# A change to a kernel

A Trainium2 kernel in raw Bass. Each change is traced through the code before it is run; then its result is given, and at the end why.

## The inputs

From the reference program:

~~~python
D_MODEL = 1024
BATCH = 1
SEQ = 256
DEPTH = 1
DEC_BATCH = 8
DEC_SEQ = 4
PAST_LEN = 2048
PAGE_SIZE = 128
POOL_WINDOWS = (2, 4, 8, 16)
POOL_GROUPS = len(POOL_WINDOWS)
POOL_GROUP_DIM = 128
POOL_DIM = POOL_GROUPS * POOL_GROUP_DIM
POOL_BUF = max(POOL_WINDOWS) - 1
N_HEADS = 8
HEAD_DK = 128
HEAD_DV = 128
QK_DIM = N_HEADS * HEAD_DK
V_DIM = N_HEADS * HEAD_DV
CONV_WIDTH = 4
CONV_DIM = 2 * QK_DIM + V_DIM
DELTA_CHUNK = 64
N_GROUPS = 4
EXPERTS_PER_GROUP = 8
N_EXPERTS = N_GROUPS * EXPERTS_PER_GROUP
TOP_K = 2
D_EXPERT = 256
IN_DIM = POOL_DIM + CONV_DIM + 2 * N_HEADS + V_DIM + 2 * D_MODEL
SPLITS = [int(s) for s in np.cumsum([POOL_DIM, CONV_DIM, N_HEADS, N_HEADS, V_DIM, D_MODEL])]
EPS = 1e-6
kernel_name = 'hybrid_pool_gdn_hmoe_step'
_drawn_inputs = setup_inputs
def setup_inputs(seed: int = 0) -> dict:
    key = jax.random.key(seed)
    ks = jax.random.split(key, 28)
    f32 = jnp.float32
    L = DEPTH
    def nrm(k, shape, scale):
        return jax.random.normal(k, shape, f32) * scale
    dt = jax.random.uniform(ks[11], (L, N_HEADS), f32, 0.001, 0.1)
    return {
        'x_prompt': nrm(ks[0], (BATCH, SEQ, D_MODEL), 1.0),
        'x_sample': nrm(ks[1], (DEC_BATCH, DEC_SEQ, D_MODEL), 1.0),
        'cache_pool': nrm(ks[2], (L, DEC_BATCH, POOL_BUF, POOL_DIM), 1.0),
        'cache_conv': nrm(ks[3], (L, DEC_BATCH, CONV_WIDTH - 1, CONV_DIM), 1.0),
        'state_delta': nrm(ks[4], (L, DEC_BATCH, N_HEADS, HEAD_DK, HEAD_DV), 0.3),
        'norm1_w': 1.0 + nrm(ks[5], (L, D_MODEL), 0.02),
        'w_in': nrm(ks[6], (L, D_MODEL, IN_DIM), D_MODEL ** -0.5),
        'w_pool': nrm(ks[7], (L, POOL_GROUPS, POOL_GROUP_DIM, POOL_GROUP_DIM), POOL_GROUP_DIM ** -0.5),
        'pool_scale': 1.0 + nrm(ks[8], (L, POOL_DIM), 0.1),
        'w_conv': nrm(ks[9], (L, CONV_WIDTH, CONV_DIM), CONV_WIDTH ** -0.5),
        'a_log': jnp.log(jax.random.uniform(ks[10], (L, N_HEADS), f32, 1.0, 16.0)),
        'dt_bias': jnp.log(jnp.expm1(dt)),
        'o_norm_w': 1.0 + nrm(ks[12], (L, HEAD_DV), 0.02),
        'w_branch_pool': nrm(ks[13], (L, POOL_DIM, D_MODEL), POOL_DIM ** -0.5),
        'w_branch_delta': nrm(ks[14], (L, V_DIM, D_MODEL), V_DIM ** -0.5),
        'w_out': nrm(ks[15], (L, D_MODEL, D_MODEL), D_MODEL ** -0.5),
        'norm2_w': 1.0 + nrm(ks[16], (L, D_MODEL), 0.02),
        'w_router_group': nrm(ks[17], (L, D_MODEL, N_GROUPS), D_MODEL ** -0.5),
        'b_router_group': nrm(ks[18], (L, N_GROUPS), 0.01),
        'w_router_expert': nrm(ks[19], (L, D_MODEL, N_GROUPS, EXPERTS_PER_GROUP), D_MODEL ** -0.5),
        'b_router_expert': nrm(ks[20], (L, N_GROUPS, EXPERTS_PER_GROUP), 0.01),
        'w_gate': nrm(ks[21], (L, N_EXPERTS, D_MODEL, D_EXPERT), D_MODEL ** -0.5),
        'w_up': nrm(ks[22], (L, N_EXPERTS, D_MODEL, D_EXPERT), D_MODEL ** -0.5),
        'w_down': nrm(ks[23], (L, N_EXPERTS, D_EXPERT, D_MODEL), D_EXPERT ** -0.5),
        'final_norm_w': 1.0 + nrm(ks[24], (D_MODEL,), 0.02),
    }
def setup_inputs(seed=0):
    import zlib
    import numpy as np
    out = dict(_drawn_inputs(seed))
    spreads = {}
    factors = {'b_router_expert': 5.374, 'final_norm_w': 2.856}
    for name, (base, spread) in spreads.items():
        noise = np.random.default_rng([zlib.crc32(name.encode()), seed]).standard_normal(out[name].shape)
        drawn = base * np.exp(spread * noise) if base else spread * noise
        out[name] = __import__('jax').numpy.asarray(drawn.astype(out[name].dtype))
    for name, factor in factors.items():
        out[name] = (out[name] * factor).astype(out[name].dtype)
    return out
~~~

## The kernel

This version passes the check below. Parts that the changes do not touch are left out, as marked.

~~~python
from contextlib import ExitStack
import concourse.bass as bass
from concourse import mybir
F32 = mybir.dt.float32
I32 = mybir.dt.int32
U32 = mybir.dt.uint32
ALU = mybir.AluOpType
ACT = mybir.ActivationFunctionType
AX = mybir.AxisListType
P = 128
D = 1024
KD = D // P
TP = 256
BD, TD = 8, 4
TS = BD * TD
T = TP + TS
TILES = [P, P, TS]
NT = len(TILES)
H = 8
DK = 128
NG = 4
PBUF = 15
CW = 4
NQKV = 3 * H
# ... lines 25 to 39 left out
EPS = 1e-6
SLOT = 8 * 256
RA = 6
# ... lines 43 to 48 left out
ARENA = 50560
CE = CW - 1 + TP
EW = CE + BD * (CW - 1 + TD)
PE0 = PBUF + TP
# ... lines 53 to 55 left out
RAWN = EW - RAWC
LEAD_GATES = 9
Z_AHEAD = 2
LATE_GATES = range(N_GATE + LEAD_GATES, N_PROJ)
# ... lines 60 to 68 stand in the diff
EVEN_GATES, ODD_GATES = (8, 9, 11, 12), (2, 3, 4, 5)
UPS, DOWNS = (13, 14, 15, 6), (7, 10, 0, 1)
N_SLOTS = 16
WO_STEPS = [(2, None)] + [(t, j) for t in range(2) for j in range(WO_ITEMS)]
LAST_STEP = len(WO_STEPS) - 1
ORDER = (2, 0, 1)
LOGIT_BANK, RANK_BANK = {2: 6, 0: 7, 1: 6}, {2: 6, 0: 7, 1: 7}
ROW_BANK = (5, 6, 7, 2)
PIECES = [(0, 0), (1, 0), (0, 1), (1, 1), (2, None)]
NY = len(PIECES)
PEEL = 2
FIRST_TURNS, TURN = 1 + NT + 2, 1 + 2 + 1 + NT
def hybrid_step(nc, x_prompt, x_sample, cache_pool, cache_conv, state_delta, norm1_w, w_in, w_pool,
# ... lines 82 to 84 left out
                new_delta_prompt, new_pool_sample, new_conv_sample, new_delta_sample):
    x_rows = [x_prompt[0, 0:P, :], x_prompt[0, P:TP, :], x_sample.rearrange("b t d -> (b t) d")]
    y_rows = [y_prompt[0, 0:P, :], y_prompt[0, P:TP, :], y_sample.rearrange("b t d -> (b t) d")]
    def dram(name, shape, dt=F32):
        return nc.dram_tensor(name, shape, dt, kind="Internal").ap()
# ... lines 90 to 96 left out
    with ExitStack() as ctx:
        def sb(name, shape, dt=F32):
# ... lines 99 to 101 left out
        ps = [ctx.enter_context(nc.psum_tensor(f"ps{i}", [P, 512], F32)) for i in range(8)]
        arena = sb("arena", [P, ARENA])
# ... lines 104 to 113 left out
        X = low.take(2 * H * P)
        XT = low.take(2 * H * P).rearrange("p (g i) -> p g i", i=P)
        aqT = low.take(2 * H * P).rearrange("p (g i) -> p g i", i=P)
# ... lines 117 to 123 left out
        St = X[:, 2 * 4 * P:2 * H * P].rearrange("p (h v) -> p h v", h=H)
# ... lines 125 to 128 left out
        qkvT = high.take(NQKV * T).rearrange("p (c t) -> p c t", c=NQKV)
        zT = high.take(H * T).rearrange("p (c t) -> p c t", c=H)
        gT = high.take(2 * KD * T).rearrange("p (c t) -> p c t", c=2 * KD)
        xt = gT.rearrange("p c t -> p (c t)")[:, 0:NT * D].rearrange("p (n d) -> p n d", n=NT)
        work0 = high.at
# ... lines 134 to 140 left out
        at = T * 9 + 4 * 32
# ... lines 142 to 150 left out
        oTok = hT.rearrange("p k t -> p (k t)")[:, 0:2 * D].rearrange("p (n d) -> p n d", n=2)
        ypT = high.take(NG * T).rearrange("p (g t) -> p g t", g=NG)
        cT = rows_d.rearrange("p r h i -> p (r h i)")[:, 0:NQKV * BD * (CW - 1)].rearrange("p (c r) -> p c r", c=NQKV)
        pcT = rbd_room[:, 0:NG * BD * PBUF].rearrange("p (c r) -> p c r", c=NG)
        RB = high.take(3 * TP).rearrange("p (r t) -> p r t", r=3)
# ... lines 156 to 159 left out
        smallT = high.take(P)
# ... lines 161 to 166 left out
        rb_room = RB.rearrange("p r t -> p (r t)")
        rb_room4 = arena[:, small_at - P - TP - 3 * TP:small_at - P]
        wpool = rb_room[:, P:P + NG * P].rearrange("p (g d) -> p g d", g=NG)
        wab = rb_room[:, P + NG * P:P + NG * P + KD * 2 * H].rearrange("p (k n) -> p k n", k=KD)
        wk = Cut(work0)
        Xd = wk.take(256)
        And = wk.take(256)
        prod = wk.take(256)
        room = wk.take(3 * H * TS)
        rbd = room[0:TS].rearrange("p (g r j i) -> p g r j i", g=SET, r=3, j=2)
        def quads(v):
            return v.rearrange("p (j e) -> p j e", j=2)
        Rq, oq, tmpq = [quads(room[:, 2 * P * i:2 * P * i + 2 * P]) for i in range(3)]
        Dq, aqq, Nq, tq, IAq, N2q, TTq = [quads(wk.take(2 * TS)) for _ in range(7)]
        kq, vnq = quads(wk.take(2 * P)), quads(wk.take(2 * P))
        vx = rb_room4.rearrange("p (b e) -> p b e", b=BD)
        zb = X.rearrange("p (g r n) -> p g r n", g=SET, r=2)
        zb_at = RA * SLOT + 2 * H * P
        assert wk.at <= work1, (wk.at, work1)
        eye4_16 = eye4[:, 0:2 * H]
        def by_tile(v, n):
            return v.rearrange("p (g c) -> p g c", c=n)
        Xc, Yt = by_tile(X[:, 0:2 * H * TILE], TILE), by_tile(X[:, 6 * H * TILE:8 * H * TILE], TILE)
# ... lines 190 to 200 stand in the diff
            n = 1
            for d in dims:
                n *= d
            v = sc[:, scat[0]:scat[0] + n]
# ... lines 205 to 209 left out
        ss1, rs1 = scal(NT), scal(NT)
        ab = scal(NT, 2 * H)
        beta, g_ = scal(NT, H), scal(NT, H)
        t1, t2, t3, t4 = scal(NT, H), scal(NT, H), scal(NT, H), scal(NT, H)
        Gc, Gl = scal(NT, H), scal(NT, H)
        rqk = scal(NT, 2 * H)
        rq, rk = rqk[:, :, 0:H], rqk[:, :, H:2 * H]
        brk, nber, kds, eGl = scal(NT, H), scal(NT, H), scal(NT, H), scal(NT, H)
        nGc = scal(NT, H)
# ... lines 219 to 222 left out
        oss, orr = scal(NT, H), scal(NT, H)
# ... lines 224 to 275 left out
        state = [v if i < 2 else (v.rearrange("p r h i -> p (r h i)") if i == 2 else v).rearrange("p (b v) -> p b v", b=BD)
# ... lines 277 to 298 left out
        S = Sems()
# ... lines 300 to 316 left out
        def _(sp):
            for n in ORDER:
                sp.dma_start(xt[0:TILES[n], n, :], x_rows[n]).then_inc(X_IN[n], 16)
            sp.dma_start(wab, w_in[0, :, AB_C:Z_C].rearrange("(k p) n -> p k n", p=P)).then_inc(S["misc_in"], 16)
            def diagonal_blocks():
                sp.wait_ge(S["prep_done"], H)
                sp.dma_start(a_image, AT.rearrange("p g i -> p (g i)")).then_inc(S["diag"], 16)
                sp.wait_ge(S["diag"], 16 * 2)
# ... lines 325 to 327 left out
                sp.wait_ge(S["sub_done"], 1)
                for m in range(8):
                    to = x_image[16 * m:16 * m + 16, :].rearrange("i (g c) -> g i c", c=TILE)
                    sp.dma_start(to[:, :, 16 * (m % 2):16 * (m % 2) + 16],
                                 Xd[16 * m:16 * m + 16, :].rearrange("g (i c) -> g i c", i=16)).then_inc(S["diag"], 16)
                sp.wait_ge(S["diag"], 16 * 18)
                sp.wait_ge(S["sd_pe"], 2)
                sp.dma_start(X[:, 0:2 * H * TILE], x_image).then_inc(S["diag"], 16)
            for i in range(A_ITEMS):
                if i >= RA:
                    s, v = item_read(i - RA)
                    sp.wait_ge(s, v)
                to = slots[i % RA]
# ... lines 341 to 351 left out
                sp.dma_start(to.rearrange("p (k n) -> p k n", n=src.shape[2]), src).then_inc(ring_in[i % RA], 16)
                if i == RA + 15:
                    sp.wait_ge(S["memsets"], 1)
                    sp.dma_start(x_image, X[:, 0:2 * H * TILE]).then_inc(S["diag"], 16)
                if i == DIAG_AT:
                    diagonal_blocks()
            def part_load(w, table, e, s):
                src = table[0, e] if isinstance(e, int) else table[0, bass.ds(e, 1)].rearrange("e a b -> (e a) b")
                a = src.shape[0] // P
                sp.dma_start(slots[s].rearrange("p (a n) -> p a n", a=a),
                             src.rearrange("(p a) n -> p a n", a=a)).then_inc(ring_in[s], 16)
            def gates(q, first, u):
                sp.wait_ge(S["m_gate"], q - 1)
                for e, s in enumerate(ODD_GATES if u else EVEN_GATES):
                    part_load(q, w_gate, first + e, s)
            def ups_downs(q, first):
                sp.wait_ge(S["m_up"], q)
                for e, s in enumerate(UPS):
                    part_load(q, w_up, first + e, s)
# ... lines 371 to 377 stand in the diff
            sp.wait_ge(S["bd_dve"], KD)
            for e, s in enumerate(UPS):
                part_load(0, w_up, e, s)
            for e, s in enumerate(DOWNS):
                if s == 7:
                    sp.wait_ge(S["out_dma"], 32)
                if s < RA:
                    held, v = item_read(max(i for i in range(A_ITEMS) if i % RA == s))
                    sp.wait_ge(held, v)
                part_load(0, w_down, e, s)
            for e, s in enumerate(ODD_GATES):
                held, v = item_read(max(i for i in range(A_ITEMS) if i % RA == s))
                sp.wait_ge(held, v)
# ... lines 391 to 398 left out
            sp.wait_ge(S["route"], 1)
            end = sp.value_load(more_i[0:1, 0:1], min_val=0, max_val=MORE_MAX) + QUADS // 2
# ... lines 401 to 403 left out
            for n in range(2):
                sp.wait_ge(S["fin_y"], 1 + n)
                sp.dma_start(y_rows[n], x2[:, n, :]).then_inc(S["yout"], 16)
            sp.wait_ge(S["fin_y"], 3)
            for j in range(4):
                sp.dma_start(y_rows[2][:, 256 * j:256 * j + 256], x2s[TS * j:TS * j + TS, :]).then_inc(S["yout"], 16)
            sp.wait_ge(S["yout"], 16 * 6)
        @block.gpsimd
        def _(pool):
            chain = [0]
            def link(ins):
                chain[0] += 1
                ins.then_inc(S["pool_chain"], 1)
                pool.wait_ge(S["pool_chain"], chain[0])
# ... lines 418 to 493 left out
            def spread(v, m, n):
                return v.unsqueeze(2).to_broadcast([m, v.shape[1], n])
            pool.wait_ge(S["conv"], NQKV)
            pool.wait_ge(S["wp_pe"], NG)
            def row_masks():
                for i, v in enumerate((g_, brk, rqk[:, :, 0:H])):
                    mask = U4[:, :] if i == 0 else ident[0:TS, 0:TS]
                    by_set = v[0:TS, 2, :].rearrange("p (j g) -> p g j", g=SET)
                    nc.gpsimd.tensor_tensor(rbd[:, :, i], mask.unsqueeze(1).unsqueeze(1).to_broadcast([TS, SET, 2, TS]),
                                            by_set.unsqueeze(3).to_broadcast([TS, SET, 2, TS]), ALU.mult).then_inc(S["decrb"], 1)
            def own_columns(j):
                for g in range(SET):
                    for i, c in enumerate((SET * j + g, H + SET * j + g)):
                        at = zb_at + (2 * g + i) * BD * TS
                        to = arena[:, at:at + BD * (TS + TD)].rearrange("p (b n) -> p b n", b=BD)[:, :, 0:TD]
# ... lines 509 to 512 left out
            for h in range(H):
# ... lines 514 to 524 left out
                if h == 2:
                    nc.gpsimd.memset(XT, 0.0).then_inc(S["memsets"], 1)
# ... lines 527 to 531 left out
            for h in range(H):
                nc.gpsimd.tensor_tensor(state[h], state[h], eGd[:, h, :].unsqueeze(2).to_broadcast([P, BD, P]),
                                        ALU.mult).then_inc(S["sd_mul"], 1)
            pool.wait_ge(S["sd_out"], 16 * H)
            fill(strU[:, :], P, [[1, P]], -1, -1, ALU.is_ge)
            link(nc.gpsimd.iota(column_no[:, :], pattern=[[1, P]], base=0, channel_multiplier=0,
                                allow_small_or_imprecise_dtypes=True))
            link(nc.gpsimd.memset(same_tok[:, :], 0.0))
            for shift in range(-P + TS, P, TS):
                link(nc.gpsimd.affine_select(out=same_tok[:, :], in_=same_tok[:, :], compare_op=ALU.not_equal, fill=1.0,
# ... lines 542 to 548 stand in the diff
                pool.wait_ge(S["wo_dve"], n + 1)
                if t == 2:
                    for g in range(4):
                        own = slice(TS * g, TS * g + TS)
                        ins = nc.gpsimd.tensor_tensor(x2d[own, :, own], x2s[own, :].rearrange("p (q k) -> p k q", k=KD),
                                                      n2bs[own, :].rearrange("p (q k) -> p k q", k=KD), ALU.mult)
# ... lines 555 to 558 left out
                else:
                    cols = slice(256 * j, 256 * j + 256)
# ... lines 561 to 563 left out
            for k in range(4):
                v = cf[:, :, k:k + 1] if k < 2 else w12[:, :, k - 2:k - 1]
                for t, m in enumerate(TILES):
# ... lines 567 to 570 left out
        def _(act):
            chain = [0]
            def link(ins):
                chain[0] += 1
                ins.then_inc(S["act_chain"], 1)
                act.wait_ge(S["act_chain"], chain[0])
# ... lines 577 to 584 left out
            def load_states(j):
                for h in range(SET * j, SET * j + SET):
                    act.dma_start(state[h], state_delta[0, :, h].rearrange("b k v -> k b v")).then_inc(S[f"s_in{j}"], 16)
            act.wait_ge(S["xn"], 1)
            nc.scalar.activation(t4[:, 0, 0:1], t4[:, 0, 0:1], ACT.Sqrt)
            def x_square(t):
                m = TILES[t]
                act.wait_ge(X_IN[t], 16)
                nc.scalar.activation(stage[0:m, D * t:D * t + D], xt[0:m, t, :], ACT.Square,
                                     accum_out=ss1[0:m, t:t + 1]).then_inc(S["sq_sum"], 1)
            def x_root(t):
                act.wait_ge(S["mean_sq"], ORDER.index(t) + 1)
                nc.scalar.activation(rs1[0:TILES[t], t:t + 1], rs1[0:TILES[t], t:t + 1], ACT.Sqrt).then_inc(S["root"], 1)
# ... lines 598 to 690 left out
            def pool_rows(g):
                act.wait_ge(S["wp_pe"], g + 1)
                nc.scalar.activation(ypT[:, g, :], ps[7][:, 0:T], ACT.Copy,
                                     scale=smallT[:, 104 + g:105 + g]).then_inc(S["wp_ev"], 1)
# ... lines 695 to 698 left out
            nc.scalar.activation(stage[0:PBUF, 0:512], ps[2][0:PBUF, :], ACT.Copy).then_inc(S["newp_ev"], 1)
            nc.scalar.activation(stage[0:TS, 512:1024], ps[6][0:TS, :], ACT.Copy).then_inc(S["newp_ev"], 1)
# ... lines 701 to 725 left out
            def inner_copies():
                act.wait_ge(S["merge"], 1)
                act.wait_ge(S["memsets"], 4)
                for i in range(2):
                    own = slice(TILE * i, TILE * i + TILE)
                    nc.scalar.activation(X64[own, :, own], Xc[own], ACT.Copy).then_inc(S["xt_ev"], 1)
            def y_middle():
                act.wait_ge(S["y_pe"], 2)
                for i in (3, 1):
                    own = slice(TILE * i, TILE * i + TILE)
                    nc.scalar.activation(flat(Yt[own]), ps[2][own, :], ACT.Copy).then_inc(S["y_ev"], 1)
            def y_outer():
                act.wait_ge(S["y_pe"], 3)
                nc.scalar.activation(flat(Y64[:, 0:H]), ps[2][HALF:P, :], ACT.Copy).then_inc(S["y_ev"], 1)
            def outer_back():
                act.wait_ge(S["xx_pe"], 3)
                nc.scalar.activation(XT[0:HALF, 0:H, HALF:P], by_tile(ps[3][0:HALF, :], HALF), ACT.Copy,
                                     scale=-1.0).then_inc(S["merge"], 1)
            for i, chained in enumerate((None, inner_copies, y_middle, None, y_outer, outer_back, None)):
                if i != 1 and chained:
                    chained()
                evac(LATE_GATES[i])
                if i == 1:
# ... lines 749 to 787 stand in the diff
                act.dma_start(x2s[TS * j:TS * j + TS, :], x_rows[2][:, 256 * j:256 * j + 256]).then_inc(S["x_in"], 16)
            def norm_rows(full_to, packed_to, w, done):
                act.dma_start(full_to, w.partition_broadcast(P)).then_inc(S[done], 16)
                for j in range(4):
# ... lines 792 to 794 left out
            def step_square(n):
# ... lines 796 to 798 left out
                nc.scalar.activation(xgT_room[:, 256 * (n % 8):256 * (n % 8) + 256], src, ACT.Square,
                                     accum_out=oss[:, t, 0 if t == 2 else j:(0 if t == 2 else j) + 1]).then_inc(S["wo_sq"], 1)
            def flip_evac(n):
                t, j = WO_STEPS[n]
                act.wait_ge(S["h2_t"], n + 1)
                if t == 2:
                    nc.scalar.activation(h2T[:, :, TP:T].rearrange("p (g c) t -> p c g t", c=2),
                                         ps[2][:, 0:256].rearrange("p (c g t) -> p c g t", c=2, g=4), ACT.Copy).then_inc(S["h2_ev"], 1)
                else:
                    nc.scalar.activation(h2T[:, 2 * j:2 * j + 2, P * t:P * t + P],
                                         ps[2 + n % 2][:, 0:256].rearrange("p (c t) -> p c t", c=2), ACT.Copy).then_inc(S["h2_ev"], 1)
            def root(t):
                act.wait_ge(S["z_dve"], 2 * ORDER.index(t) + 1)
                nc.scalar.activation(rs1[:, t:t + 1], rs1[:, t:t + 1], ACT.Sqrt).then_inc(S["z_root"], 1)
            def scale_rows(t):
# ... lines 814 to 817 left out
                nc.scalar.activation(v, v, ACT.Copy, scale=rs1[:, t:t + 1]).then_inc(S["xp"], 1)
# ... lines 819 to 841 left out
            def rows_in(q, u):
                act.wait_ge(S["m_g1"], q + 1)
                wait_from(S["m_up"], q - 1)
                nc.scalar.activation(xgT[u][:, 4:8, :].rearrange("p k t -> p (k t)"), ps[1][:, :],
                                     ACT.Copy).then_inc(S["m_xg1"], 1)
# ... lines 847 to 873 left out
            for j, (t, half) in enumerate(PIECES):
# ... lines 875 to 877 left out
                to = lead[:, t:t + 1] if half == 0 else tail_sq[:, t:t + 1]
                nc.scalar.activation(dn[:, 0:n] if t == 2 else xgT_room[:, n * j:n * j + n], src, ACT.Square,
                                     accum_out=to).then_inc(S["wo_sq"], 1)
# ... lines 881 to 886 left out
        def _(pe):
            mm = nc.tensor.matmul
            def flip(out, in_, m):
                return nc.tensor.transpose(out, in_, ident[0:m, 0:m])
# ... lines 891 to 924 left out
            def squares(j):
# ... lines 926 to 1018 left out
            QUAD = [slice(TS * g, TS * g + TS) for g in range(SET)]
# ... lines 1020 to 1078 left out
            TILES_AT = [slice(TILE * i, TILE * i + TILE) for i in range(4)]
# ... lines 1080 to 1082 left out
            def state_unit(u):
# ... lines 1084 to 1089 left out
                for i in range(2):
                    own = QUAD[2 * p + i]
# ... lines 1092 to 1112 left out
            def middle_y(k):
                if k == BESIDE:
                    pe.wait_ge(S["merge"], 1)
# ... lines 1116 to 1121 left out
            def middle_xx(k):
                if k == BESIDE:
                    pe.wait_ge(S["y_ev"], 3)
                    pe.wait_ge(S["merge"], 5)
                for g in share(k):
                    for a, b_ in ((0, 1), (2, 3)):
                        own = TILES_AT[b_]
                        mm(ps[4][TILES_AT[a], TILE * g:TILE * g + TILE], Yt[own, g, :], XT[own, g, own], start=True, stop=True)
                    own = TILES_AT[1]
                    last = mm(ps[3][own, TILE * g:TILE * g + TILE], XT[own, g, own], Yt[own, g, :], start=True, stop=True)
                if k == KD - 1:
                    last.then_inc(S["xx_pe"], 1)
            def outer_y(k):
                if k == BESIDE:
                    pe.wait_ge(S["merge"], 6)
# ... lines 1137 to 1142 left out
            def outer_xx(k):
                if k == BESIDE:
                    pe.wait_ge(S["merge"], 8)
                    pe.wait_ge(S["y_ev"], N_YEV)
                for g in share(k):
                    last = mm(ps[3 + g // H][0:HALF, HALF * (g % H):HALF * (g % H) + HALF], Y64[:, g, :], XT[HALF:P, g, HALF:P],
                              start=True, stop=True)
                if k == KD - 1:
                    last.then_inc(S["xx_pe"], 1)
            for i, chained in enumerate((inner_y, inner_xx, middle_y, middle_xx, outer_y, outer_xx, None)):
                proj(LATE_GATES[i], chained)
# ... lines 1154 to 1192 stand in the diff
                item = IN_ITEMS + d // 4
# ... lines 1194 to 1231 stand in the diff
                    ring_wait(item)
                if d >= 2:
                    pe.wait_ge(S["bd_dve"], d - 1)
                w = slots[item % RA].rearrange("p (k n) -> p k n", k=KD)
                for k in range(KD):
                    last = mm(ps[2 + d % 2][:, 0:T], w[:, k, P * (d % 2):P * (d % 2) + P], zT[:, k, :],
# ... lines 1238 to 1242 left out
            def wo_half(n, ks):
                t, j = WO_STEPS[n]
                bank = ps[4 + n % 2]
                for k in ks:
                    if t == 2:
                        for q in range(WO_ITEMS):
                            w = slots[(A_ITEMS - WO_ITEMS + q) % RA].rearrange("p (k n) -> p k n", k=KD)
                            last = mm(bank[TS * q:TS * q + TS, 0:256], merged[:, k, TP:T], w[:, k, :],
# ... lines 1251 to 1278 left out
            def step_rank(t, earlier, own):
                bank = ps[RANK_BANK[t]]
# ... lines 1281 to 1380 left out
            def quad_products(i, u, final=False):
# ... lines 1382 to 1415 left out
                for j, (t, half) in enumerate(PIECES):
                    bank = ps[4 if (NY * u + j) % 2 else 7]
# ... lines 1418 to 1441 left out
        def _(dve):
            V = nc.vector
            chain = [0]
            def link(ins):
                chain[0] += 1
                ins.then_inc(S["dve_chain"], 1)
                dve.wait_ge(S["dve_chain"], chain[0])
# ... lines 1449 to 1451 left out
            def spread(v, m, n):
                return v.unsqueeze(2).to_broadcast([m, v.shape[1], n])
# ... lines 1454 to 1457 left out
                V.tensor_scalar(rs1[0:m, t:t + 1], ss1[0:m, t:t + 1], 1.0 / D, EPS, ALU.mult, ALU.add).then_inc(S["mean_sq"], 1)
# ... lines 1459 to 1499 left out
            for n in range(NQKV):
# ... lines 1501 to 1545 left out
                if n == N_V + 3:
                    dve.wait_ge(S["ssd"], 5)
                    for t, m in enumerate(TILES):
                        by_head = ps[7][0:m, P * t:P * t + P].rearrange("p (g c) -> p c g", g=4)
# ... lines 1550 to 1556 left out
                if n == N_V + 5:
# ... lines 1558 to 1569 left out
                    for g in range(SET):
                        own = slice(TS * g, TS * g + TS)
# ... lines 1572 to 1663 left out
                    V.tensor_tensor(v, v, ps[6 + i][:, :], ALU.add).then_inc(S["sdn_dve"], 1)
# ... lines 1665 to 1696 left out
            def inner_merge():
# ... lines 1698 to 1702 left out
                V.tensor_tensor(Xc, Xc, by_tile(ps[4][:, :], TILE), ALU.subtract).then_inc(S["merge"], 1)
                dve.wait_ge(S["memsets"], 4)
                dve.wait_ge(S["merge"], 1)
                for i in (3, 1, 2, 0):
                    own = slice(TILE * i, TILE * i + TILE)
                    V.transpose(XT[own, :, own], Xc[own]).then_inc(S["merge"], 1)
            def negated(to, src):
                V.tensor_scalar(to, src, -1.0, None, ALU.mult).then_inc(S["merge"], 1)
            def middle_merge():
                dve.wait_ge(S["xx_pe"], 2)
                negated(X64[TILE:HALF, :, 0:TILE], by_tile(ps[3][TILE:HALF, :], TILE))
                for i in (2, 0):
                    own = slice(TILE * i, TILE * i + TILE)
                    negated(XT[own, :, TILE * i + TILE:TILE * i + 2 * TILE], by_tile(ps[4][own, :], TILE))
            def outer_merge():
# ... lines 1718 to 1721 left out
                negated(XT[0:HALF, H:2 * H, HALF:P], by_tile(ps[4][0:HALF, :], HALF))
# ... lines 1723 to 1725 left out
            state_adds(2)
            middle_merge()
            state_adds(3)
            spread_v(1)
# ... lines 1730 to 1783 stand in the diff
                V.tensor_tensor(merged[:, d, :], gT[:, d, :], gT[:, KD + d, :], ALU.add).then_inc(S["bd_dve"], 1)
            dve.wait_ge(S["cols"], 1)
            V.tensor_tensor(wr[:, :, :], wr[:, :, :], spread(smallT[:, 109:117], P, RW), ALU.mult).then_inc(S["bd_dve"], 1)
            dve.wait_ge(S["x_in"], 16 * (1 + 6))
# ... lines 1788 to 1792 left out
            def row_scale(t):
                if t == 2:
                    dve.wait_ge(S["ssq_pe"], 1)
                    V.tensor_scalar(rs1[:, 2:3], ps[7][:, 0:1], 1.0 / D, EPS, ALU.mult, ALU.add).then_inc(S["z_dve"], 1)
                else:
                    dve.wait_ge(S["wo_sq"], 4 * t + 5)
                    V.tensor_scalar(rs1[:, t:t + 1], oss[:, t, WO_ITEMS - 1:WO_ITEMS], lead[:, t:t + 1], 1.0 / D, ALU.add,
                                    ALU.mult).then_inc(S["z_dve"], 1)
                dve.wait_ge(S["z_root"], ORDER.index(t) + 1)
                V.reciprocal(rs1[:, t:t + 1], rs1[:, t:t + 1]).then_inc(S["z_dve"], 1)
# ... lines 1803 to 1896 left out
            def quad_acts(i, u, final=False):
# ... lines 1898 to 1914 left out
                for j, (t, half) in enumerate(PIECES):
                    bank = ps[4 if (NY * u + j) % 2 else 7]
# ... lines 1917 to 1974 left out
    for i, shape in enumerate(_OUTS):
# ... lines 1976 to 1979 left out
~~~

## The check

Each version is built for the chip and then run in the instruction-level simulator with its race detector on. The run must end, and the outputs must be finite and agree with the reference within bounds. A version can fail by a data race, a semaphore race, a deadlock, NaN or inf, wrong values, a read of memory that it has not written, or a refusal by the build. The simulator fills memory that was never written with NaN and refuses most reads of bytes that still belong to an earlier tile.

## Change 1, to the kernel above

~~~diff
--- before.py
+++ after.py
@@ -60,9 +60,9 @@
 TILE, HALF = 32, P // 2
 BESIDE = 2
 N_MERGE, N_YEV = 10, 5
-BP_AT = {2 * d + 2: d for d in range(KD)}
-OSQ = [n + 3 for n in range(2 * H)]
-SQUARES = 2 * H + 2
+GROUPS = [(c, hg) for c in range(2) for hg in range(2)]
+N_Y = len(GROUPS) + 1
+BP_BANK = [1 if d < 4 else d % 2 for d in range(KD)]
 SET = 4
 UNITS = [(j, p, half) for j in range(2) for p in range(2) for half in range(2)]
 DIAG_AT = (N_GATE + 2) // 2 + RA - 1
@@ -190,11 +190,8 @@
         half = by_tile(X[:, 2 * H * TILE:6 * H * TILE], HALF)
         X64, Y64 = half[0:HALF], half[HALF:P]
         XTc = by_tile(arena[:, work0 + 256:work0 + 256 + 2 * H * TILE], TILE)
-        rbf = RB.rearrange("p r t -> p (r t)")
-        R = [rbf[:, 0:P], rbf[:, P:2 * P]]
-        vn = [rbf[:, 2 * P:3 * P], rbf[:, 3 * P:4 * P]]
-        kd = [rbf[:, 4 * P:5 * P], rbf[:, 5 * P:6 * P]]
-        osq = [prod[:, 0:P], prod[:, P:2 * P]]
+        R4, vn4 = rb_room4[:, 0:4 * P], rb_room4[:, 4 * P:8 * P]
+        kd4 = arena[:, work0 + 256:work0 + 256 + 4 * P]
         sc = sb("sc", [P, 768])
         scat = [0]
         def scal(*dims):
@@ -371,7 +368,7 @@
                 sp.wait_ge(S["m_dn1"], q)
                 for e, s in enumerate(DOWNS):
                     part_load(q, w_down, first + e, s)
-            sp.wait_ge(S["y_done"], 6)
+            sp.wait_ge(S["y_done"], N_Y)
             sp.wait_ge(S["sd_out"], 16 * H)
             for e, s in enumerate(EVEN_GATES):
                 part_load(0, w_gate, e, s)
@@ -542,7 +539,7 @@
                                              base=shift, pattern=[[-1, P]], channel_multiplier=1))
             link(nc.gpsimd.memset(wr[:, :, NGR:8], 0.0))
             nc.gpsimd.memset(rb_[:, NGR:8], LOW).then_inc(S["cols"], 1)
-            pool.wait_ge(S["y_done"], 6)
+            pool.wait_ge(S["y_done"], N_Y)
             link(nc.gpsimd.memset(x2d, 0.0))
             pool.wait_ge(S["nb_in"], 16 * 5)
             for n, (t, j) in enumerate(WO_STEPS):
@@ -749,39 +746,36 @@
                     chained()
             def scan_vn(n):
                 act.wait_ge(S["vn_pe"], n + 1)
-                if n >= 2:
-                    act.wait_ge(S["s_pe"], n - 1)
-                nc.scalar.activation(vn[n % 2], ps[4][:, 0:P], ACT.Copy).then_inc(S["vn_ev"], 1)
-            squares = [0]
-            def o_square(src, t, h):
-                n = squares[0]
-                squares[0] += 1
-                if n >= 2:
-                    act.wait_ge(S["osq"], n - 1)
-                nc.scalar.activation(osq[n % 2], src, ACT.Square, scale=1.0 if t == 2 else rqk[:, t, h:h + 1],
-                                     accum_out=oss[:, t, h:h + 1]).then_inc(S["osq"], 1)
-            def scan_o(n):
-                c, h = divmod(n, H)
+                nc.scalar.activation(vn4, ps[3][:, :], ACT.Copy).then_inc(S["vn_ev"], 1)
+            def o_squares(n):
+                c, hg = GROUPS[n]
                 act.wait_ge(S["o_pe"], n + 1)
-                src = ps[5][:, 0:P]
-                nc.scalar.activation(oTok[:, c, h * P:(h + 1) * P], src, ACT.Copy, scale=rqk[:, c, h:h + 1])
-                o_square(src, c, h)
+                for i in range(SET):
+                    h = SET * hg + i
+                    nc.scalar.activation(oTok[:, c, h * P:(h + 1) * P], ps[4][:, P * i:P * i + P], ACT.Square,
+                                         scale=rqk[:, c, h:h + 1], accum_out=oss[:, c, h:h + 1]).then_inc(S["osq"], 1)
+            def o_root(n, v):
+                act.wait_ge(S["o_mean"], n + 1)
+                nc.scalar.activation(v, v, ACT.Sqrt).then_inc(S["o_root"], 1)
+            def store_states(heads):
+                for h in heads:
+                    act.wait_ge(S["sdn_dve"], 4 * (h // 2) + 4)
+                    act.dma_start(new_delta_sample[0, :, h].rearrange("b k v -> k b v"), state[h]).then_inc(S["sd_out"], 16)
+            nc.scalar.activation(t4[:, 0, 0:1], t4[:, 0, 0:1], ACT.Sqrt)
             act.wait_ge(S["decdve"], 9)
             for j in range(2):
-                o_square(oq[:, j], 2, j)
-            for n in range(2 * H + 1):
-                if n < 2 * H:
-                    scan_vn(n)
-                if n >= 1:
-                    scan_o(n - 1)
-                if n < H:
-                    act.wait_ge(S["sdn_dve"], 4 * (n // 2) + 4)
-                    act.dma_start(new_delta_sample[0, :, n].rearrange("b k v -> k b v"), state[n]).then_inc(S["sd_out"], 16)
-            act.wait_ge(S["s_ev"], 2 * H)
+                nc.scalar.activation(tmpq[:, j], oq[:, j], ACT.Square, accum_out=oss[:, 2, j:j + 1]).then_inc(S["osq"], 1)
+            for n, (c, hg) in enumerate(GROUPS):
+                scan_vn(n)
+                if n == 0:
+                    o_root(0, orr[:, 2, 0:2])
+                o_squares(n)
+                o_root(n + 1, orr[:, c, SET * hg:SET * hg + SET])
+                if n < 2:
+                    store_states(range(SET * n, SET * n + SET))
+            act.wait_ge(S["s_ev"], len(GROUPS))
             act.dma_start(new_delta_prompt[0, 0].rearrange("h k v -> k h v"), St).then_inc(S["out_dma"], 16)
-            act.wait_ge(S["mean_sq"], NT + 1)
-            nc.scalar.activation(orr, orr, ACT.Sqrt).then_inc(S["root"], 1)
-            act.wait_ge(S["y_done"], 6)
+            act.wait_ge(S["y_done"], N_Y)
             for n in range(2):
                 act.dma_start(x2[:, n, :], x_rows[n]).then_inc(S["x_in"], 16)
             for j in range(4):
@@ -1154,39 +1148,62 @@
                 state_unit(i)
             state_unit(len(UNITS) - 1)
             def scan_a(n):
-                c, h = divmod(n, H)
-                if n >= 2:
-                    pe.wait_ge(S["kd_done"], n - 1)
-                if n == 1:
-                    pe.wait_ge(S["merge"], N_MERGE)
-                bank = ps[2 + n % 2]
-                flip(bank[:, 0:P], qkvT[:, 2 * H + h, P * c:P * c + P], P)
-                last = flip(bank[:, P:2 * P], qkvT[:, H + h, P * c:P * c + P], P)
+                c, hg = GROUPS[n]
+                heads = list(enumerate(range(SET * hg, SET * hg + SET)))
+                pe.wait_ge(S["R_done"], n)
+                for i, h in heads:
+                    last = flip(ps[2][:, P * i:P * i + P], qkvT[:, 2 * H + h, P * c:P * c + P], P)
+                last.then_inc(S["v_pe"], 1)
+                pe.wait_ge(S["kd_done"], n)
+                for i, h in heads:
+                    last = flip(ps[5][:, P * i:P * i + P], qkvT[:, H + h, P * c:P * c + P], P)
+                last.then_inc(S["k_pe"], 1)
                 if c == 1:
-                    pe.wait_ge(S["s_ev"], h + 1)
-                    last = mm(bank[:, 2 * P:3 * P], qkvT[:, H + h, P:TP], St[:, h, :], start=True, stop=True)
-                last.then_inc(S["vt_pe"], 1)
+                    pe.wait_ge(S["s_ev"], hg + 1)
+                    for i, h in heads:
+                        last = mm(ps[0][:, P * i:P * i + P], qkvT[:, H + h, P:TP], St[:, h, :], start=True, stop=True)
+                    last.then_inc(S["ks_pe"], 1)
             def scan_b(n):
-                c, h = divmod(n, H)
+                c, hg = GROUPS[n]
                 pe.wait_ge(S["R_done"], n + 1)
+                pe.wait_ge(S["vn_ev"], n)
                 if n == 0:
                     pe.wait_ge(S["merge"], N_MERGE)
-                if n >= 1:
-                    pe.wait_ge(S["vn_ev"], n)
-                mm(ps[4][:, 0:P], XT[:, 2 * h + c, :], R[n % 2], start=True, stop=True).then_inc(S["vn_pe"], 1)
+                for i in range(SET):
+                    last = mm(ps[3][:, P * i:P * i + P], XT[:, 2 * (SET * hg + i) + c, :], R4[:, P * i:P * i + P], start=True, stop=True)
+                last.then_inc(S["vn_pe"], 1)
             def scan_c(n):
-                c, h = divmod(n, H)
+                c, hg = GROUPS[n]
                 pe.wait_ge(S["vn_ev"], n + 1)
+                pe.wait_ge(S["on"], n + 1 if n else 0)
+                for i in range(SET):
+                    h = SET * hg + i
+                    o = ps[4][:, P * i:P * i + P]
+                    if c == 1:
+                        mm(o, qkvT[:, h, P:TP], St[:, h, :], start=True, stop=False)
+                    last = mm(o, aqT[:, 2 * h + c, :], vn4[:, P * i:P * i + P], start=(c == 0), stop=True)
+                last.then_inc(S["o_pe"], 1)
                 pe.wait_ge(S["kd_done"], n + 1)
-                if n >= 1:
-                    pe.wait_ge(S["osq"], OSQ[n - 1])
-                if n >= 1:
+                if n == 0:
+                    pe.wait_ge(S["sdn_dve"], 2 * len(UNITS))
+                else:
                     pe.wait_ge(S["s_ev"], n)
-                o = ps[5][:, 0:P]
-                if c == 1:
-                    mm(o, qkvT[:, h, P:TP], St[:, h, :], start=True, stop=False)
-                mm(o, aqT[:, 2 * h + c, :], vn[n % 2], start=(c == 0), stop=True).then_inc(S["o_pe"], 1)
-                mm(ps[0][:, 0:P], kd[n % 2], vn[n % 2], start=True, stop=True).then_inc(S["s_pe"], 1)
+                for i in range(SET):
+                    last = mm(ps[6][:, P * i:P * i + P], kd4[:, P * i:P * i + P], vn4[:, P * i:P * i + P], start=True, stop=True)
+                last.then_inc(S["s_pe"], 1)
+            def sample_out():
+                pe.wait_ge(S["on"], 1)
+                for j in range(2):
+                    last = flip(ps[7][:, P * j:P * j + P], oq[:, j], P)
+                last.then_inc(S["ot_pe"], 1)
+            def scan_out(n):
+                c, hg = GROUPS[n]
+                pe.wait_ge(S["on"], n + 2)
+                pe.wait_ge(S["y_done"], n + 1)
+                for i in range(SET):
+                    h = SET * hg + i
+                    last = flip(ps[7][:, P * i:P * i + P], oTok[:, c, h * P:(h + 1) * P], P)
+                last.then_inc(S["ot_pe"], 1)
             def ring_wait(item):
                 pe.wait_ge(ring_in[item % RA], 16 * (item // RA + 1))
             def branch_pool(d):
@@ -1194,38 +1211,39 @@
                 if d % 4 == 0:
                     ring_wait(item)
                 if d >= 1:
-                    pe.wait_ge(S["bp_dve"], d)
+                    pe.wait_ge(S["bp_dve"], d if d < 4 else d - 1)
                 w = slots[item % RA].rearrange("p (k n) -> p k n", k=NG)
                 for k in range(NG):
-                    last = mm(ps[1][:, 0:T], w[:, k, P * (d % 4):P * (d % 4) + P], ypT[:, k, :],
+                    last = mm(ps[BP_BANK[d]][:, 0:T], w[:, k, P * (d % 4):P * (d % 4) + P], ypT[:, k, :],
                               start=(k == 0), stop=(k == NG - 1))
                 last.then_inc(S["bp_pe"], 1)
             pe.wait_ge(S["proj_free"], free[N_PROJ - 1])
-            for n in range(2 * H + 2):
-                if n < 2 * H:
-                    scan_a(n)
-                if 1 <= n < 2 * H + 1:
-                    scan_b(n - 1)
-                if n >= 2:
-                    scan_c(n - 2)
-                if n in BP_AT:
-                    branch_pool(BP_AT[n])
-            pe.wait_ge(S["s_ev"], 2 * H)
-            pe.wait_ge(S["bp_dve"], KD)
-            pe.wait_ge(S["sdn_dve"], 2 * len(UNITS))
-            for j in range(2):
-                for t, m in enumerate(TILES):
-                    pe.wait_ge(S["on"], t + 1)
-                    if j == 0 and t == 0:
-                        pe.wait_ge(S["osq"], SQUARES)
-                    bank = ps[2 + NT * j + t]
-                    if t == 2:
-                        last = flip(bank[:, 0:P], oq[:, j], P)
-                    for q in range(4 if t < 2 else 0):
-                        h = 4 * j + q
-                        last = flip(bank[:, q * m:(q + 1) * m], oTok[0:m, t, h * P:(h + 1) * P], m)
-                    last.then_inc(S["ot_pe"], 1)
-            pe.wait_ge(S["y_done"], 6)
+            scan_a(0)
+            scan_b(0)
+            branch_pool(0)
+            scan_c(0)
+            scan_a(1)
+            scan_b(1)
+            branch_pool(1)
+            scan_c(1)
+            scan_a(2)
+            branch_pool(2)
+            scan_b(2)
+            sample_out()
+            scan_c(2)
+            scan_a(3)
+            branch_pool(3)
+            scan_b(3)
+            scan_out(0)
+            scan_c(3)
+            scan_out(1)
+            branch_pool(4)
+            scan_out(2)
+            branch_pool(5)
+            branch_pool(6)
+            scan_out(3)
+            branch_pool(7)
+            pe.wait_ge(S["y_done"], N_Y)
             for d in range(KD):
                 item = IN_ITEMS + BP_ITEMS + d // 2
                 if d % 2 == 0:
@@ -1730,54 +1748,107 @@
             outer_merge()
             for u in range(5, len(UNITS)):
                 state_adds(u)
+            def by_head(v):
+                return v.rearrange("p (h e) -> p h e", h=SET)
             def scan_r(n):
-                c, h = divmod(n, H)
-                dve.wait_ge(S["vt_pe"], n + 1)
-                bank = ps[2 + n % 2]
-                if n >= 2:
-                    dve.wait_ge(S["vn_pe"], n - 1)
-                    dve.wait_ge(S["s_pe"], n - 1)
-                ins = V.tensor_scalar(R[n % 2], bank[:, 0:P], beta[:, c, h:h + 1], None, ALU.mult)
+                c, hg = GROUPS[n]
+                own = slice(SET * hg, SET * hg + SET)
+                dve.wait_ge(S["v_pe"], n + 1)
+                dve.wait_ge(S["vn_pe"], n)
+                ins = V.tensor_tensor(by_head(R4), by_head(ps[2][:, :]), spread(beta[:, c, own], P, P), ALU.mult)
                 if c == 1:
                     link(ins)
-                    ins = V.scalar_tensor_tensor(R[n % 2], bank[:, 2 * P:3 * P], nber[:, c, h:h + 1], R[n % 2],
-                                                 ALU.mult, ALU.add)
+                    dve.wait_ge(S["ks_pe"], hg + 1)
+                    for i in range(SET):
+                        at = slice(P * i, P * i + P)
+                        ins = V.scalar_tensor_tensor(R4[:, at], ps[0][:, at], nber[:, c, SET * hg + i:SET * hg + i + 1], R4[:, at],
+                                                     ALU.mult, ALU.add)
                 ins.then_inc(S["R_done"], 1)
-                V.tensor_scalar(kd[n % 2], bank[:, P:2 * P], kds[:, c, h:h + 1], None, ALU.mult).then_inc(S["kd_done"], 1)
+            def scan_kd(n):
+                c, hg = GROUPS[n]
+                own = slice(SET * hg, SET * hg + SET)
+                dve.wait_ge(S["k_pe"], n + 1)
+                dve.wait_ge(S["s_pe"], n)
+                V.tensor_tensor(by_head(kd4), by_head(ps[5][:, :]), spread(kds[:, c, own], P, P), ALU.mult).then_inc(S["kd_done"], 1)
             def scan_s(n):
-                c, h = divmod(n, H)
+                c, hg = GROUPS[n]
                 dve.wait_ge(S["s_pe"], n + 1)
                 if c == 0:
-                    ins = V.tensor_copy(St[:, h, :], ps[0][:, 0:P])
+                    ins = V.tensor_copy(St[:, SET * hg:SET * hg + SET, :], by_head(ps[6][:, :]))
                 else:
-                    ins = V.scalar_tensor_tensor(St[:, h, :], St[:, h, :], eGl[:, 1, h:h + 1], ps[0][:, 0:P],
-                                                 ALU.mult, ALU.add)
+                    for i in range(SET):
+                        h = SET * hg + i
+                        ins = V.scalar_tensor_tensor(St[:, h, :], St[:, h, :], eGl[:, 1, h:h + 1], ps[6][:, P * i:P * i + P],
+                                                     ALU.mult, ALU.add)
                 ins.then_inc(S["s_ev"], 1)
+            def o_mean(n, squares, to, src):
+                dve.wait_ge(S["osq"], squares)
+                V.tensor_scalar(to, src, 1.0 / P, EPS, ALU.mult, ALU.add).then_inc(S["o_mean"], 1)
+            def scan_mean(n):
+                c, hg = GROUPS[n]
+                own = slice(SET * hg, SET * hg + SET)
+                o_mean(n + 1, 2 + SET * (n + 1), orr[:, c, own], oss[:, c, own])
+            def scan_norm(n):
+                c, hg = GROUPS[n]
+                own = slice(SET * hg, SET * hg + SET)
+                dve.wait_ge(S["o_root"], n + 2)
+                link(V.reciprocal(orr[:, c, own], orr[:, c, own]))
+                link(V.tensor_tensor(orr[:, c, own], orr[:, c, own], rqk[:, c, own], ALU.mult))
+                v = by_head(oTok[:, c, 4 * P * hg:4 * P * hg + 4 * P])
+                V.tensor_tensor(v, by_head(ps[4][:, :]), spread(orr[:, c, own], P, P), ALU.mult).then_inc(S["on"], 1)
+            def sample_norm():
+                dve.wait_ge(S["o_root"], 1)
+                link(V.reciprocal(orr[:, 2, 0:2], orr[:, 2, 0:2]))
+                V.tensor_tensor(oq, oq, spread(orr[:, 2, 0:2], P, P), ALU.mult).then_inc(S["on"], 1)
+            def gated(n):
+                dve.wait_ge(S["ot_pe"], n + 1)
+                if n == 0:
+                    v, src = zT[:, :, TP:T], ps[7][:, 0:2 * P].rearrange("p (h t) -> p h t", h=H)
+                else:
+                    c, hg = GROUPS[n - 1]
+                    v, src = zT[:, SET * hg:SET * hg + SET, P * c:P * c + P], by_head(ps[7][:, :])
+                V.scalar_tensor_tensor(v, src, smallT[:, 108:109], v, ALU.mult, ALU.mult).then_inc(S["y_done"], 1)
             def branch_pool(d):
                 dve.wait_ge(S["bp_pe"], d + 1)
-                V.scalar_tensor_tensor(gT[:, d, :], gT[:, d, :], 1.0, ps[1][:, 0:T], ALU.add, ALU.mult).then_inc(S["bp_dve"], 1)
+                V.scalar_tensor_tensor(gT[:, d, :], gT[:, d, :], 1.0, ps[BP_BANK[d]][:, 0:T], ALU.add, ALU.mult).then_inc(S["bp_dve"], 1)
             dve.wait_ge(S["merge"], N_MERGE)
             dve.wait_ge(S["proj_free"], free[N_PROJ - 1])
-            for n in range(2 * H + 2):
-                if n < 2 * H:
-                    scan_r(n)
-                if n >= 2:
-                    scan_s(n - 2)
-                if n in BP_AT:
-                    branch_pool(BP_AT[n])
-            dve.wait_ge(S["osq"], SQUARES)
-            V.tensor_scalar(orr, oss, 1.0 / P, EPS, ALU.mult, ALU.add).then_inc(S["mean_sq"], 1)
-            dve.wait_ge(S["root"], NT + 1)
-            link(V.reciprocal(orr, orr))
-            for t, m in enumerate(TILES):
-                v = oTok[:, t].rearrange("p (h e) -> p h e", h=H) if t < 2 else oq
-                V.tensor_tensor(v, v, spread(orr[:, t, 0:v.shape[1]], P, P), ALU.mult).then_inc(S["on"], 1)
-            for j in range(2):
-                for t, m in enumerate(TILES):
-                    dve.wait_ge(S["ot_pe"], NT * j + t + 1)
-                    v = zT[:, 4 * j:4 * j + 4, P * t:P * t + m]
-                    V.scalar_tensor_tensor(v, ps[2 + NT * j + t][:, 0:4 * m].rearrange("p (h t) -> p h t", h=4),
-                                           smallT[:, 108:109], v, ALU.mult, ALU.mult).then_inc(S["y_done"], 1)
+            dve.wait_ge(S["sdn_pe"], len(UNITS))
+            scan_r(0)
+            scan_kd(0)
+            o_mean(0, 2, orr[:, 2, 0:2], oss[:, 2, 0:2])
+            branch_pool(0)
+            scan_s(0)
+            scan_r(1)
+            scan_kd(1)
+            sample_norm()
+            scan_mean(0)
+            scan_norm(0)
+            branch_pool(1)
+            scan_s(1)
+            scan_r(2)
+            scan_kd(2)
+            branch_pool(2)
+            scan_mean(1)
+            scan_norm(1)
+            gated(0)
+            scan_s(2)
+            scan_r(3)
+            scan_kd(3)
+            branch_pool(3)
+            scan_mean(2)
+            scan_norm(2)
+            gated(1)
+            scan_s(3)
+            gated(2)
+            scan_mean(3)
+            scan_norm(3)
+            branch_pool(4)
+            gated(3)
+            branch_pool(5)
+            branch_pool(6)
+            gated(4)
+            branch_pool(7)
             for d in range(KD):
                 dve.wait_ge(S["bd_pe"], d + 1)
                 link(V.scalar_tensor_tensor(gT[:, KD + d, :], gT[:, KD + d, :], 1.0, ps[2 + d % 2][:, 0:T], ALU.add, ALU.mult))
~~~

### Trace

1. Hunks in order.
- Constants: `BP_AT`, `OSQ`, `SQUARES` go. `GROUPS` = (0,0),(0,1),(1,0),(1,1); `N_Y` = 5; `BP_BANK` = 1,1,1,1,0,1,0,1.
- Buffers: `R4`, `vn4` are the halves of `rb_room4` (1024 columns); `kd4` is 512 columns at `work0 + 256`.
- SP and Pool: `y_done` 6 becomes `N_Y`.
- ACT: one copy `vn4` from `ps[3]`, squares from `ps[4]`, four-head roots, state stores in two batches, a warming Sqrt on `t4`.
- PE: four heads per unit; v in `ps[2]`, k in `ps[5]`, ks in `ps[0]`, vn in `ps[3]`, o in `ps[4]`, s in `ps[6]`, output flips in `ps[7]`; a hand-written order.
- DVE: matching units, `o_mean`, norm per group, `gated`.

2. Buffer extents. `rb_room4` spans `4*TP` = 1024, so `R4` 0:512 and `vn4` 512:1024 fit. It also holds `vx`, read by PE state units. `R4` is first written in `scan_r(0)` after `dve.wait_ge(S["sdn_pe"], len(UNITS))`; the wait suits the new use. `vn4` is written after `vn_pe` 1, which is later. `kd4` covers `And`, `prod` and `XTc`. DVE writes it only after `merge` `N_MERGE`, downstream of the inner merge products. Pool's `strU`, `column_no`, `same_tok` have placements in left-out lines; their wait is `sd_out`, and whether one overlaps the extra 256 columns cannot be seen.

3. First trip on PE. `scan_a(0)` passes `R_done` 0 and `kd_done` 0, flips into `ps[2]` and `ps[5]`. Is `ps[2]` still being read by `y_outer`? `outer_xx` has already waited `y_ev` `N_YEV`, so that reader is finished. The earlier use of `ps[5]` is in left-out lines; the last `proj_free` wait stands before. `scan_b(0)` waits `R_done` 1 and `merge` 10, which frees `ps[3]` and `ps[4]`. `scan_c(0)` waits `vn_ev` 1, `on` 0, then `kd_done` 1 and `sdn_dve` 16; the last is the state-adds' reading of `ps[6]` and `ps[7]`.

4. Reuse of each bank, middle trip n = 2. `ps[2]`: `R_done` 2 means `scan_r(1)` has read it. `ps[5]`: `kd_done` 2. `ps[0]`: first ks write; for n = 3, `R_done` 3 covers `scan_r(2)`'s four reads, since the increment sits on the last one. `ps[3]`: `vn_ev` 2. `ps[4]`: `on` 3 is `scan_norm(1)` (sample is 1, group 0 is 2), and that norm itself followed ACT's squares through `o_root` 3. `ps[6]`: `s_ev` 2. No bank is entered with a reader outstanding.

5. Operand reuse. `R4` rewritten after `vn_pe` n, `kd4` after `s_pe` n. `vn4` rewritten by ACT after `vn_pe` n+1; its readers in `scan_c(n-1)` precede `scan_b(n)` on PE, and the Trainium skill's TensorE page has matmuls completing in program order. `St` for hg 0 is updated by `scan_s(2)` after `s_pe` 3, later than both the ks product and the o product reading it. `scan_a(2)` needs `s_ev` 1, `scan_a(3)` `s_ev` 2: written by `scan_s(0)` and `scan_s(1)`.

6. Same-engine read after write on DVE. In `scan_r` for c = 1 `link(ins)` separates the multiply from the four accumulations, which touch disjoint quarters. `scan_norm` links reciprocal and the multiply by `rqk`. `scan_s(2)` reads `St` from `scan_s(0)`; `s_pe` 3 followed a PE wait of `s_ev` 2, so it is ordered. `scan_mean` writes `orr`, then the root comes back through ACT.

7. Could the hand order deadlock? DVE: r0, kd0, mean of the sample (`osq` 2), bp0, s0, r1, kd1, sample norm, mean0 (`osq` 6), norm0, bp1, s1. PE c0 needs only `vn_ev` 1 and DVE's kd0; a1 then supplies r1. ACT's `o_root(1)` waits `o_mean` 2, which needs a1 only, with no ACT dependency. PE c1 needs `on` 2, given by norm0. r2 needs a2, after c1, whose ACT input is `vn_ev` 2. `gated(0)` needs `ot_pe` 1 after b2: `R_done` 3 came from r2 earlier on DVE.

8. Last trips. s2 needs c2: `vn_ev` 3, `on` 3, both earlier. a3 and bp3 (`bp_dve` 3) follow; mean2 `osq` 14; norm2 gives `on` 4. `gated(1)` needs `scan_out(0)` after b3, with `R_done` 4, `on` 2, `y_done` 1. s3 needs c3: `on` 4. `gated(2)` needs `ot_pe` 3 with `y_done` 2. norm3 gives `on` 5, bp4 follows `scan_out(1)`, `gated(3)` needs `y_done` 3, `scan_out(3)` `on` 5 and `y_done` 4. Every wait is met; `y_done` ends at 5 = `N_Y`.

9. `ps[7]`: `scan_out(n)` waits `y_done` n+1, hence `gated(n)` has read. Branch banks: d = 4 writes `ps[0]` after `R_done` 4; d = 5 `ps[1]` waits `bp_dve` 4 (d = 3 read); d = 6 waits 5 (d = 4 read); d = 7 waits 6 (d = 5 read). The `d - 1` relaxation is exact.

10. Arithmetic. Squares use `scale=rqk`, mean and root give 1/rms of the scaled row, and norm multiplies `ps[4]` by `orr*rqk`: the former product. Square output goes to `oTok` as scratch and DVE overwrites it after `o_root`. Sample: column `128*j + 32*g + t` viewed as eight heads of 32 gives head `4j+g`, matching `zT[:, :, TP:T]`. In `scan_c` each quarter's pair is closed before the next `start=True` clears the bank's bits, so no open partial sum is lost.

11. Operand rules. Each DVE instruction has one PSUM tensor; `[P,4,128]` shapes agree; ACT reads PSUM and writes SBUF. `tmpq` is written after `decdve` 9; its last reader is in left-out lines. The warming Sqrt overwrites `t4`, whose late values and readers are left out.

12. `y_done` 5 no longer implies that branch 7 is finished. SP then loads slots 8, 9, 11, 12. `zb_at` places `X` at slot 7, so 8 and 9 are `XT` and `aqT`, last read in c3. `ypT` and `gT` are cut from `high` after `zT`, which is still read after `y_done`, so they lie above those slots. ACT loads `x2` and Pool clears `x2d` at that point too; if either shared `ypT`, branch 7 would race. Their places are left out.

13. Later banks: the delta branch uses `ps[2]`, `ps[3]` (`R_done` 4 and `vn_ev` 4 already waited), and w_out uses `ps[4]`, `ps[5]` (`on` 5, `kd_done` 4). `ps[6]`'s last reader, `scan_s(3)`, precedes `gated(4)` in the strict FIFO of the Vector engine.

14. Weighing: no printed line shows a fault. The riskiest new access is DVE's `R4` over `vx`, closed by the `sdn_pe` wait. What stays open is the unseen placement of `x2`, `x2d`, `strU` and the state of `t4`; a race would be the likeliest failure. The forecast is a pass.

Verdict before the run: it passes the check (chance of passing: 77 in 100).

### Result

The version passed the check. It also gave the right result on a Trainium2 chip.

## Why change 1 passed

A near version failed with a data race:

~~~text
PsumBankConflict: PSUM bank conflict (core 0): Activation READ(ps4) and the earlier PE WRITE(ps4) both use PSUM bank 4, partitions 0-31, and nothing orders them: the earlier instruction is PE instruction #1041 and engine Activation is only synchronized with PE instructions through #1038.
Prior Instruction I-2789 :  PE Matmult out=[dt.float32@ps4_set+384:[[512, 128], [1, 128]]] in=[dt.float32@arena_set+48815:[[50560, 128], [1, 128]], dt.float32@arena_set+19200:[[50560, 128], [1, 128]]] start_tensor_calc=True stop_tensor_calc=True tile_size=(128, 128) tile_position=(0, 0)  update:S[o_pe]++1
[cut]
~~~

From that version to this one:

~~~diff
--- before.py
+++ after.py
@@ -750,7 +750,7 @@
             def o_squares(n):
                 c, hg = GROUPS[n]
+                act.wait_ge(S["o_pe"], n + 1)
                 for i in range(SET):
                     h = SET * hg + i
-                    act.wait_ge(S["o_pe"], SET * n + i + 1)
                     nc.scalar.activation(oTok[:, c, h * P:(h + 1) * P], ps[4][:, P * i:P * i + P], ACT.Square,
                                          scale=rqk[:, c, h:h + 1], accum_out=oss[:, c, h:h + 1]).then_inc(S["osq"], 1)
@@ -1182,5 +1182,6 @@
                     if c == 1:
                         mm(o, qkvT[:, h, P:TP], St[:, h, :], start=True, stop=False)
-                    mm(o, aqT[:, 2 * h + c, :], vn4[:, P * i:P * i + P], start=(c == 0), stop=True).then_inc(S["o_pe"], 1)
+                    last = mm(o, aqT[:, 2 * h + c, :], vn4[:, P * i:P * i + P], start=(c == 0), stop=True)
+                last.then_inc(S["o_pe"], 1)
                 pe.wait_ge(S["kd_done"], n + 1)
                 if n == 0:
~~~

The place most easily broken is bank 4, which four heads now share. Heads own separate 128-column quarters, so a per-head handshake looks sufficient. It is not: the PSUM page counts a conflict per bank and quadrant, even at disjoint columns.

The near version incremented `o_pe` on every head's matmul and waited `SET * n + i + 1` before each square. Its message names a PE write at `ps4_set+384`, the fourth quarter. The operand `arena_set+19200` is 768 columns into `aqT`, index 6 = `2 * h + c`, so h = 3, c = 0: the first group. That write is #1041, while Activation is synchronized only through #1038. This fits the first head's increment, so the read is likely the first quarter's square; its columns are not printed.

In the passing version `last.then_inc(S["o_pe"], 1)` follows the head loop, and `act.wait_ge(S["o_pe"], n + 1)` precedes all four squares. ACT therefore enters only after the fourth matmul. Going the other way, `pe.wait_ge(S["on"], n + 1 if n else 0)` holds the next group until `scan_norm` has read the bank, itself after the squares through `osq` and `o_root`.

The trace in hindsight. The forecast was right. Step 4 came closest: it closed the reuse of `ps[4]` (`on` 3 for n = 2). No step checked ACT's entry against the fourth matmul, where the near version failed.

Step 7 is false in "which needs a1 only, with no ACT dependency": `o_mean` 2 follows `sample_norm`, which waits ACT's `o_root` 1, and `scan_mean(0)` waits `osq` 6. Those stand earlier in ACT's queue, so there is still no cycle. Its "PE c0 needs only `vn_ev` 1 and DVE's kd0" is also too narrow: `scan_c(0)` waits `sdn_dve` 16 as well, as step 3 says; the state adds that give it stand before the scan in DVE's queue.

Step 12 is false in "`XT` and `aqT`, last read in c3": `XT` is last read in `scan_b(3)`.

Steps 2, 3, 11 and 12 left `strU`, earlier `ps[5]`, `t4`, `x2` and `x2d` to omitted lines; the pass settles these for the checker.

To carry over. When per-head matmuls are batched into one PSUM bank read by another engine, check that the reader's first wait covers the last matmul into that bank, and that the next group's first matmul waits for every reader; separate columns give no protection.
